# A change to a kernel

A Trainium2 kernel in raw Bass. Each change is traced through the code before it is run; then its result is given, and at the end why.

## The inputs

From the reference program:

~~~python
D_MODEL = 1024
BATCH = 1
SEQ = 1024
DEPTH = 1
D_PLE = 256
CONV_WIDTH = 4
NORM_EPS = 1e-6
RG_WIDTH = D_MODEL // 2
RG_BLOCKS = 8
RG_BLOCK = RG_WIDTH // RG_BLOCKS
RG_C = 8.0
GDN_HEADS = 8
GDN_DK = 128
GDN_DV = 128
GDN_KEY = GDN_HEADS * GDN_DK
GDN_VAL = GDN_HEADS * GDN_DV
GDN_CHUNK = 64
S5_WIDTH = D_MODEL // 2
S5_GROUP = 16
S5_GROUPS = S5_WIDTH // S5_GROUP
S5_STATE = 64
D_MIX = RG_WIDTH + GDN_VAL + S5_WIDTH
N_IN = 2 * RG_WIDTH + 2 * GDN_KEY + 2 * GDN_VAL + 2 * GDN_HEADS + 2 * S5_WIDTH
_first_inputs = first_inputs
_narrow_inputs = first_inputs
DEPTH_2 = 2
GRID_W = 64
CTX_LEN = 256
EPS = 1e-6
LSTM_HEADS = 4
LSTM_DIM = 128
LSTM_WIDTH = LSTM_HEADS * LSTM_DIM
LSTM_CONV = 5
LSTM_CHUNK = 128
ATTN_HEADS = 8
ATTN_KV_HEADS = 2
ATTN_GROUP = ATTN_HEADS // ATTN_KV_HEADS
ATTN_DIM = 64
ATTN_WINDOW = 128
ATTN_BLOCK = 128
ROPE_BASE = 10000.0
AB_IN = sum(AB_SPLITS)
AB_OFFSETS = tuple(sum(AB_SPLITS[:i + 1]) for i in range(len(AB_SPLITS) - 1))
def setup_inputs(seed=0):
    out = dict(first_inputs(seed))
    for name, value in second_inputs(seed + 1).items():
        if name != "x":
            out[name + "_2"] = value
    return out
def setup_inputs(seed=0):
    import zlib
    import numpy as np
    out = dict(_drawn_inputs(seed))
    spreads = {}
    factors = {'norm_mix_g_2': 4.158,
     'norm_ffn_g_2': 3.122,
     'ab_conv_w_2': 7.857,
     'ab_head_g_2': 8.0,
     'gm_ln_g_2': 3.088,
     'gm_ln_b_2': 3.931,
     'gm_b_s_2': 3.008}
    for name, (base, spread) in spreads.items():
        noise = np.random.default_rng([zlib.crc32(name.encode()), seed]).standard_normal(out[name].shape)
        drawn = base * np.exp(spread * noise) if base else spread * noise
        out[name] = jnp.asarray(drawn.astype(out[name].dtype))
    for name, factor in factors.items():
        out[name] = (out[name] * factor).astype(out[name].dtype)
    return out
~~~

## The kernel

This version passes the check below. Parts that the changes do not touch are left out, as marked.

~~~python
from contextlib import ExitStack
import numpy as np
import concourse.bass as bass
from concourse import mybir
F32 = mybir.dt.float32
I32 = mybir.dt.int32
U32 = mybir.dt.uint32
ALU = mybir.AluOpType
ACT = mybir.ActivationFunctionType
AX = mybir.AxisListType
P = 128
SEQ = 1024
D = 1024
NT = SEQ // P
KD = D // P
BANK = 512
# ... lines 17 to 23 left out
        self.eng, self.sem, self.n, self.off = eng, sem, 0, 0
# ... lines 25 to 42 left out
        self.nc, self.name, self.ctx, self.sems = nc, name, ExitStack(), []
    def sb(self, name, shape, dt=F32):
        return self.ctx.enter_context(self.nc.sbuf_tensor(f"{self.name}_{name}", shape, dt))
    def sem(self, name):
        self.sems.append(self.nc.alloc_semaphore(f"{self.name}_{name}"))
        return self.sems[-1]
# ... lines 49 to 63 left out
        block = st.block()
# ... lines 65 to 78 left out
        def _(eng):
            with nc.allow_non_contiguous_dma(reason="one value per channel"):
                for i, name in enumerate(("norm_g", "ple_norm_g")):
                    eng.dma_start(C.gain[:, i, :], A[name][0].rearrange("(k p) -> p k", p=P)).then_inc(s_g, 16)
            eng.wait_ge(s_g, 32)
def stage_norm(nc, C, name, X, XT, gain, shift, nt=NT, src=None, rows_out=None, keep=None):
# ... lines 85 to 92 left out
        s_tr, s_evv, s_eva = st.sem("turned"), st.sem("evac_v"), st.sem("evac_a")
        s_rows = [st.sem("rows0"), st.sem("rows1")]
        block = st.block()
        @block.sync
        def _(eng):
            if src is not None:
                for t in range(nt):
                    eng.dma_start(X[:, t, :], src[t * P:(t + 1) * P, :]).then_inc(s_load[t], 16)
            if rows_out is not None:
                for t in range(nt):
                    eng.wait_ge(s_xn, t + 1)
                    eng.dma_start(rows_out[t * P:(t + 1) * P, :], xn[:, t % 2, :]).then_inc(s_rows[t % 2], 16)
                for q in range(2):
                    eng.wait_ge(s_rows[q], 16 * (nt // 2))
        @block.scalar
        def _(eng):
            def root(t):
                if src is not None:
                    eng.wait_ge(s_load[t], 16)
                eng.activation(junk[:, :], X[:, t, :], ACT.Square, accum_out=ssq[:, t:t + 1]).then_inc(s_ssq, 1)
                eng.wait_ge(s_ssq, t + 1)
                eng.activation(rms[:, t:t + 1], ssq[:, t:t + 1], ACT.Sqrt, bias=C.eps[:, 0:1], scale=1.0 / D).then_inc(s_rms, 1)
# ... lines 115 to 167 left out
    dst = ([("rgx", i) for i in range(4)] + [("rgg", i) for i in range(4)] + [("q", i) for i in range(8)]
           + [("k", i) for i in range(8)] + [("v", i) for i in range(8)] + [("z", i) for i in range(8)]
           + [("u", i) for i in range(4)] + [("s5g", i) for i in range(4)])
# ... lines 171 to 179 left out
        sq = st.sb("sq", [P, SEQ])
# ... lines 181 to 187 left out
        s_cv, s_cvd, s_out, s_sq, s_ss, s_nr, s_st = (st.sem(x) for x in ("cv", "cvchain", "out", "sq", "ss", "nr", "st"))
        s_sil = st.sem("sil")
        s_nd = st.sem("nd")
        block = st.block()
# ... lines 192 to 259 left out
            def root(n):
                eng.wait_ge(s_ss, lidx[n] + 1)
                if lidx[n]:
                    eng.wait_ge(s_nd, lidx[n])
                for half in range(2):
                    ins = eng.activation(nrm[:, half * 512:(half + 1) * 512], C.ps[6 + half][:, :], ACT.Sqrt, bias=C.eps[:, 0:1])
                ins.then_inc(s_nr, 1)
# ... lines 267 to 343 left out
def stage_softplus(nc, C, name, x, out, n, w, negate=False):
    with Stage(nc, name) as st:
        ab, e, u, ln, r = (st.sb(s, [n, w]) for s in ("abs", "e", "u", "ln", "r"))
        s_e, s_u, s_ln, s_a, s_v = (st.sem(s) for s in ("e", "u", "ln", "act", "dve"))
        block = st.block()
        @block.scalar
        def _(eng):
            step = Steps(eng, s_a)
            step(eng.activation(ab[:, :], x, ACT.Abs))
            eng.activation(e[:, :], ab[:, :], ACT.Exp, scale=-1.0).then_inc(s_e, 1)
            eng.wait_ge(s_u, 1)
            eng.activation(ln[:, :], u[:, :], ACT.Ln).then_inc(s_ln, 1)
# ... lines 356 to 374 left out
        par = ctx.enter_context(nc.sbuf_tensor("gdn_par", [8, 4], F32))
# ... lines 376 to 378 left out
            s_p, s_v = st.sem("par"), st.sem("dve")
            block = st.block()
            @block.sync
            def _(eng):
                with nc.allow_non_contiguous_dma(reason="one value per head"):
                    eng.dma_start(par[:, 0:1], A["gdn_a_log"].rearrange("a h -> h a")).then_inc(s_p, 16)
                    eng.dma_start(par[:, 1:2], A["gdn_dt_bias"].rearrange("a h -> h a")).then_inc(s_p, 16)
            @block.vector
            def _(eng):
                eng.wait_ge(s_p, 32)
                eng.tensor_scalar(xa[:, :], S.ab[:, 1, :], par[:, 1:2], None, ALU.add).then_inc(s_v, 1)
# ... lines 390 to 394 left out
            cols = st.sb("cols", [P, NT, 4, HEADS])
# ... lines 396 to 400 left out
            def _(eng):
                eng.activation(ea, par[:, 0:1], ACT.Exp).then_inc(s_ea, 1)
                eng.activation(R[:, 1, :], S.ab[:, 0, :], ACT.Sigmoid).then_inc(s_be, 1)
                eng.wait_ge(s_G, 1)
                eng.activation(R[:, 2, :], R[:, 0, :], ACT.Exp).then_inc(s_eG, 1)
                eng.wait_ge(s_d, 1)
                eng.activation(R[:, 4, :], g[:, :], ACT.Exp).then_inc(s_dec, 1)
# ... lines 408 to 425 left out
            def _(eng):
                eng.wait_ge(s_neg, 1)
                eng.wait_ge(s_dec, 1)
                for n in range(NT):
                    for i, q in enumerate((0, 1, 3, 4)):
                        c = (n * 4 + i) * HEADS
                        ins = eng.transpose(C.ps[0][:, c:c + HEADS], R[:, q, n * P:(n + 1) * P], C.ident[0:8, 0:8])
                ins.then_inc(s_col, 1)
            @block.sync
            def _(eng):
                eng.wait_ge(s_neg, 1)
                eng.dma_start(S.d["grow"], R[:, 0:3, :]).then_inc(s_st, 16)
                eng.wait_ge(s_cc, 1)
                eng.dma_start(S.d["gcol"], cols[:, :, :, :].rearrange("p n q h -> p n (q h)")).then_inc(s_st, 16)
                eng.wait_ge(s_st, 32)
def stage_gdn(nc, C, A, S, MIX, X):
    GH = 4
    LV = 7
    with Stage(nc, "gdn") as st:
        g2 = range(2)
        def two(name, shape):
            return [st.sb(f"{name}{g}", shape) for g in g2]
# ... lines 448 to 451 left out
        bcs = [two("bc", [P, 3, GH, P]), spare[2:4]]
        cols = [two(f"col{par}", [P, 4, HEADS]) for par in range(2)]
# ... lines 454 to 458 left out
        def sems(name):
            return [st.sem(f"{name}{g}") for g in g2]
# ... lines 461 to 465 left out
        s_lm, s_lw, s_z, s_c = st.sem("lmask"), st.sem("lmaskw"), st.sem("zero"), st.sem("chain")
        block = st.block()
        names = ("k", "q", "v")
        def f(t):
            return t[:, :, :].rearrange("p h c -> p (h c)")
# ... lines 471 to 696 left out
        sq = st.sb("sq", [P, 2, SEQ])
        z = st.sb("z", [P, 2, SEQ])
        rt = st.sb("rt", [P, 2, SEQ])
        gn = st.sb("gn", [P, 1])
        s_g, s_sq, s_ss, s_rt, s_v, s_f = (st.sem(x) for x in ("gain", "sq", "ss", "rt", "dve", "final"))
        s_zz = [st.sem("z0"), st.sem("z1")]
        md = Modulation(st, C, A, S, room_of(X), mod, cond, first, count)
        block = st.block()
# ... lines 705 to 717 left out
            def root(h):
                for half in range(2):
                    eng.wait_ge(s_ss, 2 * h + half + 1)
                    if h >= 2:
                        eng.wait_ge(s_f, h - 1)
                    eng.activation(rt[:, h % 2, half * 512:(half + 1) * 512], C.ps[2 * (h % 2) + half][:, :], ACT.Sqrt,
                                   bias=C.eps[:, 0:1], scale=1.0 / P).then_inc(s_rt, 1)
# ... lines 725 to 768 left out
            def _(eng):
                with nc.allow_non_contiguous_dma(reason="one value per channel"):
                    eng.dma_start(lam[:, :], A["rg_lambda"][0].rearrange("(t p) -> p t", p=P)).then_inc(s_l, 16)
                eng.wait_ge(s_l, 16)
# ... lines 773 to 775 left out
            bias = st.sb("bias", [P, 2, RT])
# ... lines 777 to 779 left out
            gate = st.sb("gate", [P, RT, SEQ])
# ... lines 781 to 874 left out
        mult = st.sb("mult", [P, P])
# ... lines 876 to 886 left out
        Pm, Ps, M = st.sb("Pm", [P, GB, P]), st.sb("Ps", [P, GB, P]), st.sb("M", [P, GB, L, CG])
# ... lines 888 to 896 left out
        s_par, s_bc, s_c, s_u, s_io, s_v, s_a = (st.sem(s) for s in ("par", "b", "c", "u", "iota", "dve", "act"))
        s_dt, s_pi, s_pw, s_ct, s_prep = (st.sem(s) for s in ("dt", "powersin", "powers", "cturned", "prepared"))
        s_fr, s_cs, s_F, s_Q, s_T, s_H, s_Mt, s_Mc, s_B, s_Vp, s_vr, s_C, s_Y, s_D, s_st = (st.sem(s) for s in (
            "frame", "cossin", "F", "Q", "tables", "Hcopied", "Mturned", "Mcopied", "tablecopies", "Vps", "Vread", "states",
            "yps", "ycopied", "store"))
        s_pt, s_c2, s_sc = (st.sem(s) for s in ("parturned", "cond", "silu"))
        block = st.block()
# ... lines 904 to 1215 left out
        gate = st.sb("gate", [P, ST_, SEQ])
        w = st.sb("w", [P, ST_, S5_W])
        par = st.sb("par", [P, 2, ST_])
        s_y = [st.sem(f"y{t}") for t in range(ST_)]
        s_par, s_w, s_x, s_g, s_z, s_v, s_mm, s_sig, s_f, s_yd = (st.sem(x) for x in ("par", "w", "x", "gate", "z", "dve", "mm", "sig", "final", "yd"))
# ... lines 1221 to 1223 left out
        block = st.block()
        @block.gpsimd
        def _(eng):
            step = Steps(eng, s_gn)
            eng.wait_ge(s_ng, 32)
            norm_gains(eng, step, mod, gains, ng, one, 0)
# ... lines 1230 to 1272 left out
        def _(eng):
            eng.wait_ge(s_w, 16)
            eng.wait_ge(s_z, ST_)
            for t in range(ST_):
                for half in range(2):
                    for k in range(ST_):
                        ins = eng.matmul(C.ps[(2 * t + half) % 8][:, :], w[:, k, t * P:(t + 1) * P],
                                         z[:, k, half * 512:(half + 1) * 512], start=(k == 0), stop=(k == ST_ - 1))
                    ins.then_inc(s_mm, 1)
# ... lines 1282 to 1284 left out
def stage_gemm(nc, C, name, srcs, H, mode, gain_row=None):
# ... lines 1286 to 1293 left out
        s_sg, s_v, s_ev, s_g = st.sem("sig"), st.sem("dve"), st.sem("evac"), st.sem("gain")
        block = st.block()
# ... lines 1296 to 1322 left out
        def _(eng):
            if mode == "gate":
                for u in range(NC_ * NT):
                    eng.wait_ge(s_mm[0], u + 1)
                    if u >= 2:
                        eng.wait_ge(s_ev, u - 1)
                    eng.activation(tmp[:, u % 2, :], C.ps[(u % 4) * ns][:, :], ACT.Sigmoid).then_inc(s_sg, 1)
# ... lines 1330 to 1352 left out
def stage_rms_rows(nc, C, name, X, gain_row, dst=None):
# ... lines 1354 to 1357 left out
        s_g, s_ssq, s_rms, s_v, s_x, s_st = (st.sem(x) for x in ("gain", "ssq", "rms", "dve", "x", "store"))
        block = st.block()
        @block.sync
        def _(eng):
            eng.dma_start(gr[:, :], gain_row.partition_broadcast(P)).then_inc(s_g, 16)
            if dst is not None:
                for t in range(NT):
                    eng.wait_ge(s_x, t + 1)
                    eng.dma_start(dst[t * P:(t + 1) * P, :], X[:, t, :]).then_inc(s_st, 16)
                eng.wait_ge(s_st, 16 * NT)
        @block.scalar
        def _(eng):
            for t in range(NT):
                eng.activation(junk[:, :], X[:, t, :], ACT.Square, accum_out=ssq[:, t:t + 1]).then_inc(s_ssq, 1)
                eng.wait_ge(s_ssq, t + 1)
                eng.activation(rms[:, t:t + 1], ssq[:, t:t + 1], ACT.Sqrt, bias=C.eps[:, 0:1], scale=1.0 / D).then_inc(s_rms, 1)
        @block.vector
        def _(eng):
            step = Steps(eng, s_v)
            eng.wait_ge(s_g, 16)
            for t in range(NT):
                eng.wait_ge(s_rms, t + 1)
                step(eng.reciprocal(rstd[:, t:t + 1], rms[:, t:t + 1]))
                eng.scalar_tensor_tensor(X[:, t, :], X[:, t, :], rstd[:, t:t + 1], gr[:, :], ALU.mult, ALU.mult).then_inc(s_x, 1)
# ... lines 1382 to 1385 left out
        s_l, s_t, s_c = st.sem("load"), st.sem("turned"), st.sem("copied")
        block = st.block()
        @block.sync
        def _(eng):
            eng.dma_start(pr[:, :, :], A["p"][0, 0].rearrange("(t p) c -> p t c", p=P)).then_inc(s_l, 16)
        @block.tensor
        def _(eng):
            eng.wait_ge(s_l, 16)
            for k in range(KP):
                for half in range(2):
                    for t in range(4):
                        ins = eng.transpose(C.ps[2 * k + half][:, t * P:(t + 1) * P], pr[:, 4 * half + t, k * P:(k + 1) * P], C.ident[:, :])
                    ins.then_inc(s_t, 1)
        @block.vector
        def _(eng):
            for k in range(KP):
                for half in range(2):
                    eng.wait_ge(s_t, 2 * k + half + 1)
                    eng.tensor_copy(pT[:, k, half * BANK:(half + 1) * BANK], C.ps[2 * k + half][:, :]).then_inc(s_c, 1)
class Modulation:
    def __init__(self, st, C, A, S, room, mod, sc, first, count):
        self.C, self.A, self.S, self.mod, self.sc, self.first, self.count = C, A, S, mod, sc, first, count
        wx = room.rearrange("p (b k c) -> p b k c", b=2, k=KD)
        self.w = (wx[:, 0], wx[:, 1])
        self.row, self.brow = st.sb("modrow", [2, 2, BANK]), st.sb("modbias", [count, BANK])
# ... lines 1411 to 1422 left out
        C = self.C
# ... lines 1424 to 1469 left out
def stage_route(nc, C, name, HT, w_router, idx, gate, modulation=None):
    E, CAP = w_router.shape[1], 2 * SEQ // w_router.shape[1]
# ... lines 1472 to 1480 left out
        s_w, s_mm, s_d, s_e, s_v, s_aff, s_t, s_top, s_t2 = (st.sem(x) for x in ("w", "mm", "dif", "exp", "dve", "aff", "turned", "top", "turned2"))
# ... lines 1482 to 1487 left out
        block = st.block()
        @block.gpsimd
        def _(eng):
            if modulation:
                eng.wait_ge(s_ng, 32)
                eng.wait_ge(md.s_done, 1)
                norm_gains(eng, Steps(eng, s_gn), mod, gains, ng, one, layer)
        @block.sync
        def _(eng):
            with nc.allow_non_contiguous_dma(reason="short rows"):
                eng.dma_start(wr[:, :, :], w_router.rearrange("(k p) e -> p k e", p=P)).then_inc(s_w, 16)
                if modulation:
                    md.bias(eng)
                    md.load(eng, 0)
                    md.load(eng, 1)
                    eng.dma_start(ng[:, 0, :], A["norm_mix_g_2"][layer].rearrange("(k p) -> p k", p=P)).then_inc(s_ng, 16)
                    eng.dma_start(ng[:, 1, :], A["norm_ffn_g_2"][layer].rearrange("(k p) -> p k", p=P)).then_inc(s_ng, 16)
# ... lines 1505 to 1523 left out
        def _(eng):
            eng.wait_ge(s_d, 1)
            eng.activation(aff[:, :, :], aff[:, :, :], ACT.Exp).then_inc(s_e, 1)
            if modulation:
                md.rows(eng, range(count))
                md.finish(eng)
# ... lines 1530 to 1553 left out
def stage_moe(nc, C, name, X, xrows, yacc, idx, gate, gain, shift, wg, wu, wd, gt_row):
    E = wg.shape[0]
    HB = BANK
    TURNS = E // 2
    with Stage(nc, name) as st:
        two = range(2)
# ... lines 1560 to 1569 left out
        s_xv, s_xa, s_g, s_u, s_si, s_h, s_ht, s_hv, s_ha, s_y, s_y0, s_y1, s_z, s_v = (st.sem(x) for x in (
# ... lines 1571 to 1574 left out
        block = st.block()
# ... lines 1576 to 1669 left out
        def _(eng):
            def evac_x(i, q):
                eng.wait_ge(s_xt[q], i + 1)
                for k in range(4, KD):
                    ins = eng.activation(xT[:, k, :], C.ps[1][:, (k - 4) * P:(k - 3) * P], ACT.Identity,
                                         bias=shift[:, k:k + 1], scale=gain[:, k:k + 1])
# ... lines 1676 to 1741 left out
def stage_gmlp_v(nc, C, A, HT, V):
    NCV = GM_H // BANK
    with Stage(nc, "gmv") as st:
# ... lines 1745 to 1749 left out
        s_mm, s_gl, s_bn, s_ag, s_sd, s_v, s_o = (st.sem(x) for x in ("mm", "gelu", "bn", "aggr", "sd", "dve", "out"))
        block = st.block()
        @block.sync
        def _(eng):
            for c in range(NCV):
                if c >= 2:
                    eng.wait_ge(s_mm, NT * (c - 1))
                eng.dma_start(w[:, c % 2, :, :], A["gm_w_in_2"][0][:, GM_H + c * BANK:GM_H + (c + 1) * BANK]
                              .rearrange("(k p) c -> p k c", p=P)).then_inc(s_w[c % 2], 16)
# ... lines 1759 to 1770 left out
        def _(eng):
            for u in range(NCV * NT):
                c, t = u // NT, u % NT
                eng.wait_ge(s_mm, u + 1)
                eng.activation(V[:, t, c * BANK:(c + 1) * BANK], C.ps[u % 8][:, :], ACT.Gelu_apprx_tanh).then_inc(s_gl, 1)
            eng.wait_ge(s_ag, NT)
            eng.activation(sd[:, :], ag[:, :, 1], ACT.Sqrt, bias=C.eps[:, 0:1]).then_inc(s_sd, 1)
# ... lines 1778 to 1791 left out
def stage_gmlp_u(nc, C, name, A, HT, V, UT, part, parts):
# ... lines 1793 to 1795 left out
    with Stage(nc, name) as st:
# ... lines 1797 to 1807 left out
        s_p, s_wt, s_wc, s_uu, s_ug, s_ex, s_ec, s_m, s_v, s_o = (st.sem(x) for x in (
            "par", "wsturned", "wscopied", "ups", "ugelu", "exps", "excopied", "mixed", "dve", "out"))
        block = st.block()
# ... lines 1811 to 1858 left out
        def _(eng):
            for t in range(NU):
                for half in range(2):
                    eng.wait_ge(s_uu, 2 * t + half + 1)
                    eng.activation(UT[:, t, half * BANK:(half + 1) * BANK], C.ps[2 * (t % 2) + half][:, :], ACT.Gelu_apprx_tanh).then_inc(s_ug, 1)
# ... lines 1864 to 1883 left out
ML_H, CTX = 4, 256
ALL = CTX + SEQ
NA_ = ALL // P
AT_D = 64
def stage_ab_proj(nc, C, A, HA, S):
    w_in = A["ab_w_in_2"][0]
    AQ, AK, AV, AO, AG = 0, 512, 1024, 1536, 2048
    BQ, BK, BV = AG + 16, AG + 16 + 512, AG + 16 + 512 + 128
# ... lines 1892 to 1896 left out
    with Stage(nc, "abp") as st:
# ... lines 1898 to 1908 left out
        s_par, s_mm, s_ev, s_cv, s_o, s_v, s_pm, s_rp, s_rd, s_pad = (st.sem(x) for x in ("par", "mm", "ev", "conv", "out", "dve", "permps", "rope", "roped", "pad"))
        s_st = [st.sem("st0"), st.sem("st1")]
# ... lines 1911 to 1913 left out
        block = st.block()
# ... lines 1915 to 1919 left out
        def _(eng):
            def load(c, b):
                if c < 3:
                    eng.dma_start(w[:, b, :, :], w_in[:, chunk_cols[c]:chunk_cols[c] + BANK].rearrange("(k p) c -> p k c", p=P)).then_inc(s_w[b], 32)
                elif c == 3:
                    for g in range(2):
                        for t in range(4):
                            col = BQ + (g * 4 + t) * AT_D
# ... lines 1928 to 2001 left out
        def _(eng):
# ... lines 2003 to 2011 left out
            for n, (kind, i) in enumerate(tiles):
                eng.wait_ge(s_mm, n + 1)
                ps = [C.ps[4 * (n % 2) + b] for b in range(3)]
                if kind in ("q", "k"):
# ... lines 2016 to 2019 left out
                    for half in range(2):
                        at = CTX + 4 + 2 + half * BANK
# ... lines 2022 to 2049 left out
            for x in range(4):
                dst = (S.gi, S.gf)[x % 2][:, x // 2, :]
# ... lines 2052 to 2062 left out
        def _(eng):
# ... lines 2064 to 2072 left out
            for n, (kind, i) in enumerate(tiles):
                if kind in ("q", "k"):
# ... lines 2075 to 2077 left out
                    wt = cw[:, n, :]
# ... lines 2079 to 2083 left out
                elif kind in ("bq", "bk"):
                    i5 = n - 12
                    x = cv[:, i5 % 2, 0:SEQ]
                    dst = S.bq[:, i, :] if kind == "bq" else S.bk[:, :]
# ... lines 2088 to 2101 left out
        def _(eng):
            for n in range(12):
# ... lines 2104 to 2111 left out
                else:
                    eng.dma_start(S.d["m" + kind][rows, :], o[:, n % 2, CTX:]).then_inc(s_st[n % 2], 16)
# ... lines 2114 to 2116 left out
            for q in range(2):
                eng.wait_ge(s_st[q], 16 * 6)
                eng.wait_ge(s_vst[q], 16 * (NA_ // 2))
def stage_ml_rows(nc, C, S):
    W = 2 * ALL
    with Stage(nc, "mlr") as st:
        reset = st.sb("reset", [ML_H, W])
# ... lines 2124 to 2130 stand in the diff
        ch = lambda t, d: t[:, d, :].rearrange("p (n c) -> p n c", c=P)
        @block.vector
        def _(eng):
            step = Steps(eng, s_v)
            step(eng.memset(reset[:, :], 1.0))
            step(eng.memset(reset[:, 0:W:P], 0.0))
            step(eng.memset(m[:, :, 0:1], 0.0))
            step(eng.tensor_scalar(fl(en), fl(S.gsp), -1.0, None, ALU.mult))
# ... lines 2139 to 2145 left out
            for d in range(2):
                sh = [ML_H, NA_, P]
                step(eng.tensor_tensor(ch(al, d), m[:, d, 0:NA_].unsqueeze(2).to_broadcast(sh), ch(M, d), ALU.subtract))
                step(eng.tensor_tensor(ch(wt, d), ch(a, d), ch(M, d)[:, :, P - 1:P].to_broadcast(sh), ALU.subtract))
            eng.tensor_tensor(fl(en), fl(b), fl(M), ALU.add).then_inc(s_e, 1)
            eng.wait_ge(s_x, 3)
            step(eng.tensor_scalar(fl(wt), fl(wt), float(P ** -0.5), None, ALU.mult))
            for i, src in enumerate((M, al, en, a, wt)):
# ... lines 2154 to 2160 stand in the diff
            eng.activation(fl(al), fl(al), ACT.Exp).then_inc(s_x, 1)
            eng.activation(fl(wt), fl(wt), ACT.Exp).then_inc(s_x, 1)
            eng.activation(fl(en), fl(en), ACT.Exp, scale=-1.0).then_inc(s_x, 1)
        @block.tensor
        def _(eng):
# ... lines 2166 to 2185 stand in the diff
        g2 = range(2)
        def two(nm, shape):
# ... lines 2188 to 2207 stand in the diff
        def _(eng):
            def turn(i, par, later):
                n = i * 2 + par
                k, q, v, bc, col = (t[par] for t in (ks, qs, vs, bcs, cols))
                for g in g2:
                    t0 = at[g](n) * P
                    if later > 1:
                        eng.wait_ge(s_S[g], n - 1)
                        if out:
                            eng.wait_ge(s_h[g], n - 1)
                    chan = lambda x: x.rearrange("(h p) t -> p h t", p=P)
                    eng.dma_start(k[g][:, :, :], chan(S.d["mk"])[:, :, bass.ds(t0, P)]).then_inc(s_ld[par][g], 16)
# ... lines 2220 to 2226 stand in the diff
            by_pairs(eng, steps, turn)
        @block.gpsimd
        def _(eng):
            def turn(i, par, later):
                n = i * 2 + par
                for g in g2:
                    eng.wait_ge(s_ld[par][g], i * nld + nld)
                    if later:
                        eng.wait_ge(s_nm[g], n)
                    eng.tensor_tensor(qa[g][:, :, :], qs[par][g][:, :, :], bcs[par][g][:, 1], ALU.mult).then_inc(s_qa[g], 1)
# ... lines 2237 to 2240 left out
        def _(eng):
            if first:
                eng.wait_ge(s_z, 4)
            def turn(i, par, later):
                n = i * 2 + par
                k, q, v, bc, col = (t[par] for t in (ks, qs, vs, bcs, cols))
                for g in g2:
# ... lines 2248 to 2252 left out
                    ins.then_inc(s_kT[g], 1)
                    if out:
                        for h in range(GH):
                            ins = eng.matmul(b[g][:, h * P:(h + 1) * P], k[g][:, h, :], q[g][:, h, :], start=True, stop=True)
                        ins.then_inc(s_qk[g], 1)
                for g in g2:
                    if out:
                        eng.wait_ge(s_SD[g], n + 1)
                        eng.wait_ge(s_qa[g], n + 1)
                        if later:
# ... lines 2263 to 2278 stand in the diff
        def _(eng):
            def turn(i, par, later):
                n = i * 2 + par
                k, q, v, bc, col = (t[par] for t in (ks, qs, vs, bcs, cols))
                for g in g2:
                    eng.wait_ge(s_kT[g], n + 1)
                    for h in range(GH):
                        ins = eng.activation(kw[g][:, h, :], c[g][:, h * P:(h + 1) * P], ACT.Copy, scale=col[g][:, 1, h:h + 1])
                    ins.then_inc(s_kw[g], 1)
                    if out:
                        eng.wait_ge(s_df[g], n + 1)
                        eng.activation(f(DT[g]), f(DT[g]), ACT.Exp, scale=-1.0).then_inc(s_DT[g], 1)
            by_pairs(eng, steps, turn)
        @block.vector
        def _(eng):
# ... lines 2294 to 2300 stand in the diff
                k, q, v, bc, col = (t[par] for t in (ks, qs, vs, bcs, cols))
                if out:
                    for g in g2:
                        eng.wait_ge(s_ld[par][g], i * nld + nld)
                        for h in range(GH):
                            ins = eng.tensor_scalar(DT[g][:, h, :], bc[g][:, 0, h, :], col[g][:, 0, h:h + 1], 0.0, ALU.subtract, ALU.max)
                        ins.then_inc(s_df[g], 1)
                    for g in g2:
                        eng.wait_ge(s_DT[g], n + 1)
                        eng.wait_ge(s_qk[g], n + 1)
                        eng.scalar_tensor_tensor(f(SD[g]), b[g][:, :], scale, f(DT[g]), ALU.mult, ALU.mult).then_inc(s_sd0[g], 1)
                        eng.wait_ge(s_sd0[g], n + 1)
                        eng.tensor_tensor(SD[g][:, :, :], SD[g][:, :, :], masks[g][:, :].unsqueeze(1).to_broadcast([P, GH, P]),
                                          ALU.mult).then_inc(s_SD[g], 1)
                for g in g2:
# ... lines 2316 to 2390 stand in the diff
    GH = 4
    units = [(n, g) for n in range(NT) for g in range(2)]
    with Stage(nc, "attn") as st:
        madd = st.sb("madd", [P, LOC + P])
# ... lines 2395 to 2398 left out
        s_sk, s_sc, s_el, s_ec, s_m, s_e, s_v, s_p, s_tr, s_cp, s_pv, s_po = (
            st.sem(x) for x in ("sink", "scores", "evloc", "evctx", "max", "exp", "dve", "p", "turned", "copied", "pv", "out"))
        block = st.block()
        scale = AT_D ** -0.5
# ... lines 2403 to 2410 left out
        def _(eng):
            eng.dma_start(sink[:, :], A["ab_sink_2"][0].partition_broadcast(P)).then_inc(s_sk, 16)
        @block.tensor
        def _(eng):
            def scores(u):
                n, g = units[u]
                ps = slice(AT_D * g, AT_D * (g + 1))
                at, lo, nb = *blocks(n)[0], len(blocks(n))
# ... lines 2419 to 2457 left out
        def _(eng):
# ... lines 2459 to 2463 left out
            for u, (n, g) in enumerate(units):
                q = u % 2
                at, nb = blocks(n)[0][0], len(blocks(n))
# ... lines 2467 to 2490 left out
        def _(eng):
# ... lines 2492 to 2504 left out
            for u, (n, g) in enumerate(units):
# ... lines 2506 to 2513 left out
                for h in range(GH):
                    row = Sc[:, q, h, lo:]
# ... lines 2516 to 2522 left out
def first_block(nc, C, A, S, X, mod, gains, cond):
    with ExitStack() as ctx:
        S.ab = ctx.enter_context(nc.sbuf_tensor("ab", [8, 2, SEQ], F32))
        S.xr = ctx.enter_context(nc.sbuf_tensor("xr", [P, RG_W // P, SEQ], F32))
        with nc.sbuf_tensor("hT1", [P, KD, SEQ], F32) as HT:
# ... lines 2528 to 2530 left out
        with nc.sbuf_tensor("mix1", [P, (RG_W + GDN_W + S5_W) // P, SEQ], F32) as MIX:
# ... lines 2532 to 2537 left out
    with nc.sbuf_tensor("hT2", [P, KD, SEQ], F32) as HT, nc.sbuf_tensor("pT", [P, 2, SEQ], F32) as pT:
# ... lines 2539 to 2542 left out
def mixer_ab(nc, C, A, S, X, mod, gains):
    with ExitStack() as ctx:
        def sb(name, shape, c=ctx):
            return c.enter_context(nc.sbuf_tensor(name, shape, F32))
        S.bq, S.bk, S.kc, S.bv = sb("bq", [P, 4, SEQ]), sb("bk", [P, SEQ]), sb("kc", [P, CTX]), sb("bv", [P, NA_, P])
        with ExitStack() as rows:
            S.gi, S.gf = sb("gi", [ML_H, 2, ALL], rows), sb("gf", [ML_H, 2, ALL], rows)
            with nc.sbuf_tensor("hA", [P, KD, ALL], F32) as HA:
                stage_norm(nc, C, "n3", X, HA[:, :, CTX:], gains[:, 0, 0, 0, :], mod[:, 0, 0:KD, 0])
                with nc.sbuf_tensor("ctx", [P, CTX // P, D], F32) as CX:
                    stage_norm(nc, C, "n3c", CX, HA[:, :, 0:CTX], gains[:, 0, 0, 1, :], mod[:, 0, 0:KD, 1], nt=CTX // P, src=A["ctx_2"][0])
                stage_ab_proj(nc, C, A, HA, S)
            S.gsp = sb("gsp", [ML_H, 2, ALL], rows)
            flat = lambda t: t[:, :, :].rearrange("p d t -> p (d t)")
            stage_softplus(nc, C, "mlsp", flat(S.gf), flat(S.gsp), ML_H, 2 * ALL, negate=True)
            stage_ml_rows(nc, C, S)
        MB = sb("mixAB", [P, 8, SEQ])
# ... lines 2560 to 2567 stand in the diff
            stage_ml_out(nc, C, A, S, HX, MB)
        W = A["ab_w_out_2"][0]
        rows = plain_rows(W[0:512, :], 4) + [
            (slice(64 * g, 64 * g + 64), slice(4, 8), W[512 + 256 * g:768 + 256 * g, :].rearrange("(t d) c -> d t c", d=AT_D))
            for g in range(2)]
        stage_gemm(nc, C, "abo", [(MB, rows, 8)], X, "add", gain_row=S.d["mod"][0, 2 * D:3 * D])
def mixer_gmlp(nc, C, A, S, X, mod, gains):
    PARTS = 2
    with nc.sbuf_tensor("hG", [P, KD, SEQ], F32) as HT, nc.sbuf_tensor("vG", [P, NT, GM_H], F32) as V:
        stage_norm(nc, C, "n5", X, HT, gains[:, 1, 0, 0, :], mod[:, 1, 0:KD, 0])
        stage_gmlp_v(nc, C, A, HT, V)
        with nc.sbuf_tensor("uT", [P, GM_H // P // PARTS, SEQ], F32) as UT:
# ... lines 2580 to 2584 left out
def ffn(nc, C, A, S, X, mod, gains, l, modulation=None):
    gain, shift = gains[:, l, 1, 0, :], mod[:, l, 3 * KD:4 * KD, 0]
    E = A["moe_w_router_2"].shape[2]
    with nc.sbuf_tensor(f"idx{l}", [P, E], U32) as idx, nc.sbuf_tensor(f"gates{l}", [P, E], F32) as gate:
        with nc.sbuf_tensor(f"hF{l}", [P, KD, SEQ], F32) as HT:
            stage_norm(nc, C, f"nf{l}", X, HT, gain, shift, rows_out=S.d["xrows"])
            stage_route(nc, C, f"route{l}", HT, A["moe_w_router_2"][l], idx, gate, modulation)
        stage_moe(nc, C, f"moe{l}", X, S.d["xrows"], S.d["yacc"], idx, gate, gain, shift,
                  A["moe_w_gate_2"][l], A["moe_w_up_2"][l], A["moe_w_down_2"][l], S.d["mod"][l, 5 * D:6 * D])
def build(nc, A, out):
    C, S = Names(), Names()
# ... lines 2596 to 2602 stand in the diff
            return ctx.enter_context(nc.sbuf_tensor(name, shape, F32))
        C.ident, C.ones, C.up_incl, C.low_incl = (sb(x, [P, P]) for x in ("ident", "ones", "up_incl", "low_incl"))
        C.eps, C.gain = sb("eps", [P, 1]), sb("gain", [P, 2, KD])
        C.ps = [ctx.enter_context(nc.psum_tensor(f"ps{b}", [P, BANK], F32)) for b in range(8)]
        mod, gains = sb("mod", [P, 2, 6 * KD, 2]), sb("gains", [P, 2, 2, 2, KD])
# ... lines 2608 to 2616 left out
def rope_tables():
# ... lines 2618 to 2620 left out
    row, col = (tok // grid).astype(np.float32), (tok % grid).astype(np.float32)
# ... lines 2622 to 2631 left out
    A = {k[3:]: nc.dram_tensor(k, a.shape, mybir.dt.from_np(a.dtype), kind="ExternalInput").ap() for k, a in arrays.items()}
# ... lines 2633 to 2636 left out
~~~

## The check

Each version is built for the chip and then run in the instruction-level simulator with its race detector on. The run must end, and the outputs must be finite and agree with the reference within bounds. A version can fail by a data race, a semaphore race, a deadlock, NaN or inf, wrong values, a read of memory that it has not written, or a refusal by the build. The simulator fills memory that was never written with NaN and refuses most reads of bytes that still belong to an earlier tile.

## Change 1, to the kernel above

~~~diff
--- before.py
+++ after.py
@@ -2124,7 +2124,7 @@
         b, a, M, wt, al, en = (st.sb(x, [ML_H, 2, ALL]) for x in ("b", "a", "M", "wt", "alpha", "eneg"))
         m = st.sb("m", [ML_H, 2, NA_ + 1])
         B = st.sb("B", [ML_H, 5, ALL])
-        cols = st.sb("cols", [P, 2, NA_, 2, ML_H])
+        cols = st.sb("cols", [P, 2, NA_, 3, ML_H])
         s_v, s_e, s_x, s_t, s_c, s_cc, s_st = (st.sem(x) for x in ("dve", "toexp", "exp", "natural", "cols", "colscopied", "store"))
         block = st.block()
         fl = lambda t: t[:, :, :].rearrange("p d t -> p (d t)")
@@ -2154,7 +2154,7 @@
                 eng.tensor_copy(B[:, i, 0:CTX], src[:, 1, 0:CTX][:, ::-1]).then_inc(s_t, 1)
                 eng.tensor_copy(B[:, i, CTX:], src[:, 1, CTX:][:, ::-1]).then_inc(s_t, 1)
             eng.wait_ge(s_c, 1)
-            eng.tensor_copy(cols[:, :, :, :, :].rearrange("p d n x h -> p (d n x h)"), C.ps[0][:, 0:2 * NA_ * 2 * ML_H]).then_inc(s_cc, 1)
+            eng.tensor_copy(cols[:, :, :, :, :].rearrange("p d n x h -> p (d n x h)"), C.ps[0][:, 0:2 * NA_ * 3 * ML_H]).then_inc(s_cc, 1)
         @block.scalar
         def _(eng):
             eng.wait_ge(s_e, 1)
@@ -2166,20 +2166,20 @@
             eng.wait_ge(s_t, 10)
             for d in range(2):
                 for n in range(NA_):
-                    for x in range(2):
-                        c = ((d * NA_ + n) * 2 + x) * ML_H
-                        row = (a, wt)[x][:, 0, :] if d == 0 else B[:, 3 + x, :]
+                    for x in range(3):
+                        c = ((d * NA_ + n) * 3 + x) * ML_H
+                        row = (a, wt, en)[x][:, 0, :] if d == 0 else B[:, (3, 4, 2)[x], :]
                         ins = eng.transpose(C.ps[0][:, c:c + ML_H], row[:, n * P:(n + 1) * P], C.ident[0:ML_H, 0:ML_H])
             ins.then_inc(s_c, 1)
         @block.sync
         def _(eng):
             eng.wait_ge(s_t, 10)
-            for x, t in enumerate((M, al, en)):
+            for x, t in enumerate((M, al)):
                 eng.dma_start(S.d["mrow"][:, 0, x, :], t[:, 0, :]).then_inc(s_st, 16)
                 eng.dma_start(S.d["mrow"][:, 1, x, :], B[:, x, :]).then_inc(s_st, 16)
             eng.wait_ge(s_cc, 1)
             eng.dma_start(S.d["mcol"], cols[:, :, :, :, :].rearrange("p d n x h -> p d n (x h)")).then_inc(s_st, 16)
-            eng.wait_ge(s_st, 112)
+            eng.wait_ge(s_st, 80)
 def stage_mlstm(nc, C, S, name, steps, fwd_at, bwd_at, Cst, Nst, HX, first):
     GH = ML_H
     with Stage(nc, name) as st:
@@ -2188,20 +2188,21 @@
             return [st.sb(f"{nm}{g}", shape) for g in g2]
         def sems(nm):
             return [st.sem(f"{nm}{g}") for g in g2]
-        DT, SD, qa, kw, rt = (two(x, [P, GH, P]) for x in ("DT", "SD", "qa", "kw", "rt"))
+        DT, SD, qa, kw = (two(x, [P, GH, P]) for x in ("DT", "SD", "qa", "kw"))
+        rt = two("rt", [P, GH])
         ks, qs, vs = ([two(f"{x}{par}", [P, GH, P]) for par in g2] for x in ("k", "q", "v"))
-        bcs = [two(f"bc{par}", [P, 3, GH, P]) for par in g2]
-        cols = [two(f"col{par}", [P, 2, GH]) for par in g2]
+        bcs = [two(f"bc{par}", [P, 2, GH, P]) for par in g2]
+        cols = [two(f"col{par}", [P, 3, GH]) for par in g2]
         s_ld = [sems(f"load{par}") for par in g2]
-        s_kT, s_qk, s_kw, s_df, s_DT, s_sd0, s_SD, s_qa, s_nm, s_up, s_h, s_S, s_rt, s_r2 = (sems(x) for x in (
-            "kTps", "qkps", "kw", "dif", "DT", "sd0", "SD", "qa", "numps", "upps", "h", "state", "rt", "recip"))
+        s_kT, s_qk, s_kw, s_df, s_DT, s_sd0, s_SD, s_qa, s_nm, s_up, s_h, s_S, s_N, s_rt, s_r2 = (sems(x) for x in (
+            "kTps", "qkps", "kw", "dif", "DT", "sd0", "SD", "qa", "numps", "upps", "h", "state", "norm", "rt", "recip"))
         s_z = st.sem("zero")
         a, b, c, d = ([C.ps[4 * g + i] for g in g2] for i in range(4))
         block = st.block()
         f = lambda t: t[:, :, :].rearrange("p h c -> p (h c)")
         at = (fwd_at, bwd_at)
         out = HX is not None
-        nld = (7 if out else 4) * 16
+        nld = (6 if out else 4) * 16
         masks = (C.up_incl, C.low_incl)
         scale = float(P ** -0.5)
         @block.sync
@@ -2220,7 +2221,7 @@
                     eng.dma_start(v[g][:, :, :], S.d["mv"][bass.ds(t0, P), :].rearrange("t (h e) -> t h e", h=GH)).then_inc(s_ld[par][g], 16)
                     eng.dma_start(col[g][:, :, :].rearrange("p x h -> p (x h)"),
                                   S.d["mcol"][:, g, bass.ds(at[g](n), 1), :].rearrange("p a c -> p (a c)")).then_inc(s_ld[par][g], 16)
-                    for x in (range(3) if out else (1,)):
+                    for x in (range(2) if out else (1,)):
                         eng.dma_start(bc[g][:, x, :, :], S.d["mrow"][:, g, x, bass.ds(t0, P)].partition_broadcast(P)).then_inc(s_ld[par][g], 16)
                     if out:
                         eng.dma_start(q[g][:, :, :], chan(S.d["mq"])[:, :, bass.ds(t0 - CTX, P)]).then_inc(s_ld[par][g], 16)
@@ -2263,16 +2264,16 @@
                             eng.wait_ge(s_h[g], n)
                         for h in range(GH):
                             hs = slice(h * P, (h + 1) * P)
-                            eng.matmul(a[g][:, hs], v[g][:, h, :], SD[g][:, h, :], start=True, stop=False)
-                            eng.matmul(a[g][:, hs], Cst[g][:, h, :], qa[g][:, h, :], start=False, stop=True)
-                            eng.matmul(d[g][:, hs], C.ones[:, :], SD[g][:, h, :], start=True, stop=False)
-                            ins = eng.matmul(d[g][:, hs], Nst[g][:, h, :], qa[g][:, h, :], start=False, stop=True)
+                            eng.matmul(a[g][:, hs], SD[g][:, h, :], v[g][:, h, :], start=True, stop=False)
+                            eng.matmul(a[g][:, hs], qa[g][:, h, :], Cst[g][:, h, :], start=False, stop=True)
+                            eng.matmul(d[g][:, h:h + 1], SD[g][:, h, :], C.ones[:, 0:1], start=True, stop=False)
+                            ins = eng.matmul(d[g][:, h:h + 1], qa[g][:, h, :], Nst[g][:, h:h + 1], start=False, stop=True)
                         ins.then_inc(s_nm[g], 1)
                     eng.wait_ge(s_kw[g], n + 1)
                     for h in range(GH):
                         hs = slice(h * P, (h + 1) * P)
                         eng.matmul(b[g][:, hs], kw[g][:, h, :], v[g][:, h, :], start=True, stop=True)
-                        ins = eng.matmul(c[g][:, hs], kw[g][:, h, :], C.ones[:, :], start=True, stop=True)
+                        ins = eng.matmul(c[g][:, h:h + 1], kw[g][:, h, :], C.ones[:, 0:1], start=True, stop=True)
                     ins.then_inc(s_up[g], 1)
             by_pairs(eng, steps, turn)
         @block.scalar
@@ -2294,7 +2295,7 @@
             if first:
                 for g in g2:
                     eng.memset(f(Cst[g]), 0.0).then_inc(s_z, 1)
-                    eng.memset(f(Nst[g]), 0.0).then_inc(s_z, 1)
+                    eng.memset(Nst[g][:, :], 0.0).then_inc(s_z, 1)
                 eng.wait_ge(s_z, 4)
             def turn(i, par, later):
                 n = i * 2 + par
@@ -2316,75 +2317,87 @@
                     edge = P - 1 if g == 0 else 0
                     if out:
                         eng.wait_ge(s_nm[g], n + 1)
-                        eng.scalar_tensor_tensor(f(rt[g]), d[g][:, :], -1.0, bc[g][:, 2].rearrange("p h c -> p (h c)"), ALU.mult, ALU.max).then_inc(s_rt[g], 1)
+                        eng.scalar_tensor_tensor(rt[g][:, :], d[g][:, 0:GH], -1.0, col[g][:, 2, :], ALU.mult, ALU.max).then_inc(s_rt[g], 1)
                         eng.wait_ge(s_rt[g], n * 2 + 1)
-                        eng.tensor_tensor(f(rt[g]), f(rt[g]), d[g][:, :], ALU.max).then_inc(s_rt[g], 1)
+                        eng.tensor_tensor(rt[g][:, :], rt[g][:, :], d[g][:, 0:GH], ALU.max).then_inc(s_rt[g], 1)
                         eng.wait_ge(s_rt[g], n * 2 + 2)
-                        eng.reciprocal(f(rt[g]), f(rt[g])).then_inc(s_r2[g], 1)
+                        eng.reciprocal(rt[g][:, :], rt[g][:, :]).then_inc(s_r2[g], 1)
                         eng.wait_ge(s_r2[g], n + 1)
-                        dst = HX[g][:, :, bass.ds((at[g](n) - CTX // P) * P, P)]
-                        eng.tensor_tensor(dst, a[g][:, :].rearrange("p (h t) -> p h t", h=GH), rt[g][:, :, :], ALU.mult).then_inc(s_h[g], 1)
+                        dst = HX[g][:, bass.ds(at[g](n) - CTX // P, 1), :, :].rearrange("p a h c -> p (a h) c")
+                        eng.tensor_tensor(dst, a[g][:, :].rearrange("p (h t) -> p h t", h=GH),
+                                          rt[g][:, :].unsqueeze(2).to_broadcast([P, GH, P]), ALU.mult).then_inc(s_h[g], 1)
                     else:
                         eng.wait_ge(s_ld[par][g], i * nld + nld)
                     eng.wait_ge(s_up[g], n + 1)
                     for h in range(GH):
                         hs = slice(h * P, (h + 1) * P)
                         eng.scalar_tensor_tensor(Cst[g][:, h, :], Cst[g][:, h, :], bc[g][:, 1, h, edge:edge + 1], b[g][:, hs], ALU.mult, ALU.add)
-                        ins = eng.scalar_tensor_tensor(Nst[g][:, h, :], Nst[g][:, h, :], bc[g][:, 1, h, edge:edge + 1], c[g][:, hs], ALU.mult, ALU.add)
-                    ins.then_inc(s_S[g], 1)
+                    eng.tensor_tensor(Nst[g][:, :], Nst[g][:, :], bc[g][:, 1, :, edge], ALU.mult).then_inc(s_N[g], 1)
+                    eng.wait_ge(s_N[g], n + 1)
+                    eng.tensor_tensor(Nst[g][:, :], Nst[g][:, :], c[g][:, 0:GH], ALU.add).then_inc(s_S[g], 1)
             by_pairs(eng, steps, turn)
 def stage_ml_out(nc, C, A, S, HX, MB):
     with Stage(nc, "mlo") as st:
-        hh, sq, rt = (st.sb(x, [P, 2, SEQ]) for x in ("h", "sq", "rt"))
+        hh, sq = (st.sb(x, [P, 2, ML_H, P]) for x in ("h", "sq"))
+        ss, rt = (st.sb(x, [P, NT, ML_H]) for x in ("ss", "rt"))
         og = st.sb("og", [P, ML_H, SEQ])
         hg = st.sb("hg", [P, ML_H])
-        s_l, s_h, s_sq, s_ss, s_rt, s_v, s_f = (st.sem(x) for x in ("load", "h", "sq", "ss", "rt", "dve", "final"))
+        s_hg, s_og, s_h, s_sq, s_rt, s_r, s_n, s_tr, s_f, s_gg = (st.sem(x) for x in (
+            "headgain", "gate", "h", "square", "root", "recip", "normed", "turned", "final", "gained"))
         block = st.block()
         @block.sync
         def _(eng):
             with nc.allow_non_contiguous_dma(reason="one value per channel"):
-                eng.dma_start(hg[:, :], A["ab_head_g_2"][0].rearrange("(t p) -> p t", p=P)).then_inc(s_l, 16)
-            eng.dma_start(og[:, :, :], S.d["mo"].rearrange("(t p) s -> p t s", p=P)).then_inc(s_l, 16)
+                eng.dma_start(hg[:, :], A["ab_head_g_2"][0].rearrange("(t p) -> p t", p=P)).then_inc(s_hg, 16)
+            eng.dma_start(og[:, :, :], S.d["mo"].rearrange("(t p) s -> p t s", p=P)).then_inc(s_og, 16)
         @block.vector
         def _(eng):
-            step = Steps(eng, s_v)
-            def add(h):
-                eng.tensor_tensor(hh[:, h % 2, :], HX[0][:, h, :], HX[1][:, h, :], ALU.add).then_inc(s_h, 1)
+            def add(t):
+                if t >= 2:
+                    eng.wait_ge(s_tr, t - 1)
+                    eng.wait_ge(s_sq, ML_H * (t - 1))
+                eng.tensor_tensor(hh[:, t % 2], HX[0][:, t], HX[1][:, t], ALU.add).then_inc(s_h, 1)
             add(0)
-            eng.wait_ge(s_l, 32)
+            for t in range(NT):
+                if t + 1 < NT:
+                    add(t + 1)
+                eng.wait_ge(s_rt, t + 1)
+                eng.reciprocal(rt[:, t, :], rt[:, t, :]).then_inc(s_r, 1)
+                eng.wait_ge(s_r, t + 1)
+                eng.wait_ge(s_h, t + 1)
+                eng.tensor_tensor(hh[:, t % 2], hh[:, t % 2], rt[:, t, :].unsqueeze(2).to_broadcast([P, ML_H, P]),
+                                  ALU.mult).then_inc(s_n, 1)
+                if t == 0:
+                    eng.wait_ge(s_gg, ML_H)
+                eng.wait_ge(s_tr, t + 1)
+                ts = slice(t * P, (t + 1) * P)
+                eng.tensor_tensor(MB[:, 0:ML_H, ts], C.ps[t % 2][:, :].rearrange("p (h c) -> p h c", h=ML_H), og[:, :, ts],
+                                  ALU.mult).then_inc(s_f, 1)
+        @block.scalar
+        def _(eng):
+            def root(t):
+                eng.wait_ge(s_h, t + 1)
+                for h in range(ML_H):
+                    eng.activation(sq[:, t % 2, h, :], hh[:, t % 2, h, :], ACT.Square, accum_out=ss[:, t, h:h + 1]).then_inc(s_sq, 1)
+                eng.wait_ge(s_sq, ML_H * (t + 1))
+                eng.activation(rt[:, t, :], ss[:, t, :], ACT.Sqrt, bias=C.eps[:, 0:1], scale=1.0 / P).then_inc(s_rt, 1)
+            root(0)
+            root(1)
+            eng.wait_ge(s_hg, 16)
+            eng.wait_ge(s_og, 16)
             for h in range(ML_H):
-                if h + 1 < ML_H:
-                    if h >= 1:
-                        eng.wait_ge(s_f, h)
-                        eng.wait_ge(s_sq, h)
-                    add(h + 1)
-                r = rt[:, h % 2, :]
-                eng.wait_ge(s_rt, 2 * h + 2)
-                step(eng.reciprocal(r, r))
-                step(eng.scalar_tensor_tensor(r, r, hg[:, h:h + 1], hh[:, h % 2, :], ALU.mult, ALU.mult))
-                eng.tensor_tensor(MB[:, h, :], r, og[:, h, :], ALU.mult).then_inc(s_f, 1)
-        @block.scalar
-        def _(eng):
-            for h in range(ML_H):
-                eng.wait_ge(s_h, h + 1)
-                if h >= 2:
-                    eng.wait_ge(s_ss, 2 * (h - 1))
-                eng.activation(sq[:, h % 2, :], hh[:, h % 2, :], ACT.Square).then_inc(s_sq, 1)
-                for half in range(2):
-                    eng.wait_ge(s_ss, 2 * h + half + 1)
-                    if h >= 2:
-                        eng.wait_ge(s_f, h - 1)
-                    eng.activation(rt[:, h % 2, half * BANK:(half + 1) * BANK], C.ps[2 * (h % 2) + half][:, :], ACT.Sqrt,
-                                   bias=C.eps[:, 0:1], scale=1.0 / P).then_inc(s_rt, 1)
+                eng.activation(og[:, h, :], og[:, h, :], ACT.Copy, scale=hg[:, h:h + 1]).then_inc(s_gg, 1)
+            for t in range(2, NT):
+                root(t)
         @block.tensor
         def _(eng):
-            for h in range(ML_H):
-                eng.wait_ge(s_sq, h + 1)
-                if h >= 2:
-                    eng.wait_ge(s_rt, 2 * (h - 1))
-                for half in range(2):
-                    eng.matmul(C.ps[2 * (h % 2) + half][:, :], C.ones[:, :], sq[:, h % 2, half * BANK:(half + 1) * BANK],
-                               start=True, stop=True).then_inc(s_ss, 1)
+            for t in range(NT):
+                eng.wait_ge(s_n, t + 1)
+                if t >= 2:
+                    eng.wait_ge(s_f, t - 1)
+                for h in range(ML_H):
+                    ins = eng.transpose(C.ps[t % 2][:, h * P:(h + 1) * P], hh[:, t % 2, h, :], C.ident[:, :])
+                ins.then_inc(s_tr, 1)
 def stage_attn(nc, C, A, S, MB):
     LOC = 3 * P
     KW = LOC + CTX
@@ -2560,8 +2573,8 @@
         stage_attn(nc, C, A, S, MB)
         with ExitStack() as state:
             Cst = [sb(f"stateC{g}", [P, ML_H, P], state) for g in range(2)]
-            Nst = [sb(f"stateN{g}", [P, ML_H, P], state) for g in range(2)]
-            HX = [sb(f"hx{g}", [P, ML_H, SEQ], state) for g in range(2)]
+            Nst = [sb(f"stateN{g}", [P, ML_H], state) for g in range(2)]
+            HX = [sb(f"hx{g}", [P, NT, ML_H, P], state) for g in range(2)]
             NCX = CTX // P
             stage_mlstm(nc, C, S, "mlc", NCX, lambda n: n * 1, lambda n: n * -1 + (NCX - 1), Cst, Nst, None, True)
             stage_mlstm(nc, C, S, "mlx", NT, lambda n: n + NCX, lambda n: n * -1 + (NCX + NT - 1), Cst, Nst, HX, False)
@@ -2596,7 +2609,7 @@
     scratch = dict(rgg=[RG_W, SEQ], q=[GDN_W, SEQ], k=[GDN_W, SEQ], v=[GDN_W, SEQ], z=[GDN_W, SEQ], u=[S5_W, SEQ],
                    s5g=[S5_W, SEQ], y5=[S5_W, SEQ], pad=[P, 8], grow=[HEADS, 3, SEQ], gcol=[P, NT, 4 * HEADS],
                    mod=[2, 6 * D], xrows=[SEQ, D], yacc=[SEQ, D], mq=[512, SEQ], mk=[512, ALL], mo=[512, SEQ], mv=[ALL, 512],
-                   mrow=[ML_H, 2, 3, ALL], mcol=[P, 2, NA_, 2 * ML_H])
+                   mrow=[ML_H, 2, 2, ALL], mcol=[P, 2, NA_, 3 * ML_H])
     S.d = {k: nc.dram_tensor(f"scratch_{k}", shape, F32, kind="Internal").ap() for k, shape in scratch.items()}
     with ExitStack() as ctx:
         def sb(name, shape):
~~~

### Trace

1. Hunks in order.
- ml_rows: `cols` becomes [P,2,NA_,3,ML_H]; the copy out of `C.ps[0]` and the transposes use a factor of 3, taking rows `(a, wt, en)` or `B[:, (3, 4, 2)[x], :]`; the `mrow` stores drop `en`; the `s_st` total becomes 80.
- mlstm setup: `rt` [P,GH], `bc` [P,2,GH,P], `col` [P,3,GH], new `s_N`, `nld` 6.
- mlstm load: `mrow` loop over range(2).
- mlstm PE: operands swapped; `d` and `c` receive one column per head.
- mlstm DVE: `Nst` memset; denominators [P,4]; `HX` indexed by tile; `Nst` update in two ops.
- ml_out: rewritten by token tile, with new `hh`, `sq`, `ss`, `rt`, ten semaphores and banks 0 and 1.
- mixer_ab and build: shapes of `Nst`, `HX`, `mrow`, `mcol`.

2. Does the wider column table fit and hold the right rows? NA_ = 1280/128 = 10, so there are 2*10*3*4 = 240 fp32 columns, within the bank's 512. First c = 0; a middle one (d=1, n=0, x=2) is (10*3+2)*4 = 128; last is (19*3+2)*4 = 236, ending at 240. B is filled by `enumerate((M, al, en, a, wt))`, so a=3, wt=4, en=2, matching the tuple. `en` at d=0 is written by ACT, whose third `s_x` increment DVE awaits with `eng.wait_ge(s_x, 3)` before the B copies; PE waits `s_t` 10, which those copies raise. The chain reaches PE. SBUF growth is 320 bytes per partition, small.

3. Do the DMA counts agree? Row stores: 2 tensors * 2 = 4, or 64, plus `mcol` 16, gives 80. Loads with `out`: k, v, col, bc0, bc1, q = 6. Without: k, v, col, bc1 = 4. `mcol`'s last dim is 12 and `col` flattens to 12; `mrow` has x size 2 and indices 0 and 1. Every count matches.

4. Are the swapped matmuls the same mathematics? SD has s on partitions and t free, so `SD.T @ v` gives [t, e]; `qa` is [key, t] and `Cst` [key, e], again [t, e]. `SD.T @ ones[:, 0:1]` gives the row sum for each t in column h, and `qa.T @ Nst[:, h:h+1]` adds to it. `kw.T @ ones` gives one value per key, the shape of `Nst` [P, ML_H]. The denominators then sit with tokens on partitions, and `col[g][:, 2, :]` holds `en` by token and head: both [128,4].

5. Can `start=True` in one column of `d` damage another head's sum? The Trainium skill's PSUM page says the first matmul of a group clears bits over the whole bank, not data. In `d`, head h issues start then add, and only then does head h+1 start; head 0's data is finished. The interleaved `a` group is in another bank. In `c` nothing accumulates. For h=3 the last matmul raises `s_nm`, and the skill's TensorE page says matmuls complete in program order. Nothing is lost.

6. Does DVE read only written columns? It reads `d[g][:, 0:GH]` and `c[g][:, 0:GH]`, four columns each, after `s_nm` n+1 and `s_up` n+1. Each DVE op has at most one PSUM tensor input: first `d` with `col`, then `rt` with `d`, then `a` with broadcast `rt`, then `Nst` with `c`. Legal. The `rt` steps are separated by `s_rt` 2n+1 and 2n+2, then `s_r2` n+1.

7. Is the state update ordered? `Nst` times alpha raises `s_N`; `eng.wait_ge(s_N[g], n + 1)` precedes the add, which raises `s_S`. At n=0 the value is 1, at n=7 it is 8. The four `Cst` updates carry no increment but precede this on DVE's strict FIFO, and `s_S` comes after a further wait. The multiply overwrites `Nst` only after `s_nm` and `s_up`, so PE's read of it is over. `bc[g][:, 1, :, edge]` is [P,4] with step 128, the per-head alpha that `Cst` also uses. The next turn's reuse of `c` and `Cst` depends on PE waits partly in left-out lines 2248 to 2252; `s_S` still covers the last read of `c` and the last state write, as it did. The initial memsets raise `s_z` four times in all.

8. Can a load overwrite `col` or `bc` too early? Load n waits `s_S` n-1 and `s_h` n-1, meaning turn n-2 is finished. The new read of `col[:, 2]` precedes `s_h`, and the reads of `bc[:, 1]` precede `s_S`. Covered.

9. `HX` destination: `at[g](n) - 2` gives 0..7 forward and 7..0 backward. Merging a size-1 `a` with `h` has consistent strides, and the result [P,4,128] agrees with `a` and broadcast `rt`. All of `HX` is written before ml_out reads it.

10. ml_out by hand. DVE: add(0), add(1) raise `s_h` to 2. ACT: root(0) makes four squares, waits `s_sq` 4, then takes the root, `s_rt` 1; root(1) gives 2. Then ACT waits both loads, scales `og` four times, `s_gg` 4. DVE meanwhile waits `s_rt` 1, inverts, waits `s_r` 1 and `s_h` 1, scales hh[0], `s_n` 1, then waits `s_gg` 4; root(1) needed only `s_h` 2, already given. PE transposes into bank 0, `s_tr` 1; DVE multiplies into MB, `s_f` 1. No cycle at the start.

11. Middle trip, t=1: add(2) waits `s_tr` 1 and `s_sq` 4, so hh[0]'s transposes and squares are done. ACT's root(2) waits `s_h` 3. PE at t=2 waits `s_n` 3 and `s_f` 1, so bank 0 has been read. Last, t=7: no add; `s_rt` 8, `s_n` 8, PE's `s_f` 6, `s_tr` 8. While DVE reads one bank PE can write only the other. The in-place scaling of `hh` follows `s_rt`, itself after ACT's `s_sq` wait, so the squares cannot see scaled data.

12. Could scaling `og` by `hg` be wrong? `hg` is [channel, head], and after the transpose channels are on partitions; `og[:, h, :]` has the same layout. `ACT.Copy` with a per-partition scale is also how `kw` is made. The mean over 128 free elements replaces the ones-matmul mean: same divisor and eps. `og` arrives under its own semaphore, ACT waits 16 on each, and DVE reads it only after `s_gg` 4.

13. Name check: `f(rt)` and `f(Nst)` are gone along with the 3-D shapes; each new semaphore has its increment and wait; `mrow` index 2 has no remaining printed reader.

14. Weighing: no fault stands. The riskiest new access is the single-column accumulation in `d`; it is closed by the adjacent `start=True` / `start=False` pair per head and by `eng.wait_ge(s_nm[g], n + 1)`. Residual doubt lies in the left-out PE waits and in one-column fp32 matmuls, for which no printed rule forbids the shape. The forecast is that the version should pass.

Verdict before the run: it passes the check (chance of passing: 88 in 100).

### Result

The version passed the check.

## Why change 1 passed

A near version failed with a data race:

~~~text
PsumBankConflict: PSUM bank conflict (core 0): DVE READ(ps3) and the earlier PE WRITE(ps3) both use PSUM bank 3, partitions 0-31, and nothing orders them: the earlier instruction is PE instruction #5100 and engine DVE is only synchronized with PE instructions through #5092.
Prior Instruction I-11852 :  PE Matmult out=[dt.float32@ps3_set+7:[[512, 128], [1, 1]]] in=[dt.float32@ones_set:[[128, 128], [1, 1]], dt.float32@mlx_kw0_set+384:[[512, 128], [1, 128]]] start_tensor_calc=True stop_tensor_calc=True tile_size=(128, 128) tile_position=(0, 0)  update:S[mlx_upps0]++1
[cut]
~~~

From that version to this one:

~~~diff
--- before.py
+++ after.py
@@ -2274,5 +2274,5 @@
                         hs = slice(h * P, (h + 1) * P)
                         eng.matmul(b[g][:, hs], kw[g][:, h, :], v[g][:, h, :], start=True, stop=True)
-                        ins = eng.matmul(d[g][:, GH + h:GH + h + 1], kw[g][:, h, :], C.ones[:, 0:1], start=True, stop=True)
+                        ins = eng.matmul(c[g][:, h:h + 1], kw[g][:, h, :], C.ones[:, 0:1], start=True, stop=True)
                     ins.then_inc(s_up[g], 1)
             by_pairs(eng, steps, turn)
@@ -2335,5 +2335,5 @@
                     eng.tensor_tensor(Nst[g][:, :], Nst[g][:, :], bc[g][:, 1, :, edge], ALU.mult).then_inc(s_N[g], 1)
                     eng.wait_ge(s_N[g], n + 1)
-                    eng.tensor_tensor(Nst[g][:, :], Nst[g][:, :], d[g][:, GH:2 * GH], ALU.add).then_inc(s_S[g], 1)
+                    eng.tensor_tensor(Nst[g][:, :], Nst[g][:, :], c[g][:, 0:GH], ALU.add).then_inc(s_S[g], 1)
             by_pairs(eng, steps, turn)
 def stage_ml_out(nc, C, A, S, HX, MB):
~~~

The place most likely to break is the state-sum matmul beside the denominator reads. With `C.ps[4 * g + i]`, group 0 has `c` in bank 2 and `d` in bank 3. After `s_nm`, DVE reads `d[g][:, 0:GH]` twice. PE meanwhile needs only `s_kw` before the update matmuls, so nothing orders these against the reads. Here they write `b` and `c[g][:, h:h + 1]`, not `d`, so the banks differ.

The near version wrote `d[g][:, GH + h:GH + h + 1]`. Its message names that write: `ps3_set+7` is GH+3, `mlx_kw0_set+384` is head 3, and `mlx_upps0` is `s_up[0]`. DVE had synchronised only through PE #5092, eight before #5100, consistent with the eight update matmuls of group 0. The DVE reader is cut off; it is likely a denominator read after `s_nm`.

The deciding rule is the PSUM page's, and the message applies it: two engines may not access one bank and 32-partition quadrant at once, even at disjoint columns.

In this version `c` is read after `s_up`, and ACT's read of `c` precedes `s_kw`. The next write of `d` follows `eng.wait_ge(s_h[g], n)`, which comes after both denominator reads.

The trace in hindsight. The forecast was right. Steps 5 and 6 came nearest: they put the sums in `c` and the denominators in `d` and name the waits. But neither asks whether PE's update matmuls may run during the `d` reads, which is what makes the separate bank necessary.

Step 14 names the accumulation and `s_nm` as the closing line. `s_nm` orders only the earlier matmuls, not the update writes that follow.

Step 7's reuse of `c` partly rests on left-out lines, as it admits, and on "as it did".

The result settles the doubts about those waits and one-column matmuls for the simulator alone; a chip run is not run.

To carry over. When a change shrinks matmul outputs to a few PSUM columns, check by bank, not by column, that every later PE write into a bank is ordered after another engine's pending reads of it.
